# A change to a kernel

A Trainium2 kernel in Tile. Each change is traced through the code before it is run; then its result is given, and at the end why.

## The inputs

From the reference program:

~~~python
D_MODEL = 1024
BATCH = 1
SEQ = 1024
DEPTH = 1
D_SSM = 384
SSM_GROUP = 16
N_SSM_GROUPS = D_SSM // SSM_GROUP
SSM_STATE = 64
POOL_WINDOWS = (2, 4, 8, 16)
N_POOL_GROUPS = len(POOL_WINDOWS)
POOL_GROUP = 64
D_POOL = N_POOL_GROUPS * POOL_GROUP
MAX_WINDOW = max(POOL_WINDOWS)
SGU_HEADS = 6
SGU_HEAD_DIM = 64
D_SGU = SGU_HEADS * SGU_HEAD_DIM
CHUNK = 128
D_MIX = D_SSM + D_POOL + D_SGU
D_IN = D_SSM + D_POOL + 2 * D_SGU
D_FF = ((8 * D_MODEL // 3 + 255) // 256) * 256
EPS = 1e-6
kernel_name = "hybrid_s5_pool_sgu_trunk"
_first_inputs = setup_inputs
_narrow_inputs = setup_inputs
~~~

The reference program's inputs, by name, type and shape:

~~~text
x: float32 [1, 1024, 1024]
g_mix: float32 [1, 1024]
w_in: float32 [1, 1024, 1408]
A_re: float32 [1, 24, 64]
A_im: float32 [1, 24, 64]
log_dt: float32 [1, 24]
B_re: float32 [1, 24, 64, 16]
B_im: float32 [1, 24, 64, 16]
C_re: float32 [1, 24, 16, 64]
C_im: float32 [1, 24, 16, 64]
D_skip: float32 [1, 384]
w_glu: float32 [1, 384, 384]
b_glu: float32 [1, 384]
w_pool: float32 [1, 4, 64, 64]
pool_scale: float32 [1, 256]
sgu_ln_g: float32 [1, 384]
sgu_ln_b: float32 [1, 384]
w_spatial: float32 [1, 6, 128, 128]
b_spatial: float32 [1, 6, 128]
w_out: float32 [1, 1024, 1024]
g_ffn: float32 [1, 1024]
w_gate: float32 [1, 1024, 2816]
w_up: float32 [1, 1024, 2816]
w_down: float32 [1, 2816, 1024]
g_final: float32 [1024]
~~~

## The kernel

This version passes the check below. Parts that the changes do not touch are left out, as marked.

~~~python
import math
from contextlib import ExitStack
import numpy as np
import concourse.bass as bass
import concourse.tile as tile
from concourse import mybir
from concourse._compat import with_exitstack
F32 = mybir.dt.float32
F32R = mybir.dt.float32r
I32 = mybir.dt.int32
AF = mybir.ActivationFunctionType
ALU = mybir.AluOpType
PSUM = bass.MemoryType.PSUM
P = 128
D = 1024
NT = 1024
KD = D // P
DFF = 2816
NF = DFF // P
D_SSM = 384
G = 24
CH = 16
NS = 64
L = 8
EPS = 1e-6
WINDOWS = (2, 4, 8, 16)
NCW, NCR, NCC, NDO, NDR = (int(v) for v in '0,1,6,9,24'.split(","))
N4, N5, NSB, NWO = (int(v) for v in '11,9,4,6'.split(","))
SEQ = '0v1woBu2uuup'
SEQ2 = 'aVYqYYAGb'
KA = [int(c) for c in '567']
KB = [k for k in (3, 4, 0, 1, 2, 5, 6, 7) if k not in KA]
ENG = dict(e.split(":") for e in 'sq:0,wq:001,tc:101,ts:010,m1:101,m2:001,ps:01010,vl:100,ln:0,wl:0,wo:0,vq:000,vv:111,vs:000,t1:0000,t2:0110,T2:0010,T3:0010,T4:0000,gs:1111,fl:0001,cq:0,pw:1,gz:0001,rs:0000,dg:0,am:00,fg:1001,fa:0011'.split(","))
NVT = 2
NWARM = 11
NTAIL = 4
@with_exitstack
def trunk(ctx: ExitStack, tc: tile.TileContext, A, O):
    nc = tc.nc
    V, S, GP, PE, SY = nc.vector, nc.scalar, nc.gpsimd, nc.tensor, nc.sync
    mult, add, sub = ALU.mult, ALU.add, ALU.subtract
    def en(key, i=0, default="0"):
        v = ENG.get(key, default)
        return GP if v[i % len(v)] == "1" else V
    def behind(first, *later):
        for i in later:
            tc.add_manual_dep(i.ins, first.ins.name, mybir.DependencyInfo(mybir.DependencyClass.NoSync, mybir.DependencyReason.DATA), reason="order")
    const = ctx.enter_context(tc.tile_pool(name="const", bufs=1))
    dram = ctx.enter_context(tc.tile_pool(name="dram", bufs=1, space=bass.MemoryType.DRAM))
    sc4, scK, scR = ExitStack(), ExitStack(), ExitStack()
    kst = scK.enter_context(tc.tile_pool(name="kst", bufs=1, side="right"))
    bigp = sc4.enter_context(tc.tile_pool(name="bigp", bufs=1))
    s4 = sc4.enter_context(tc.tile_pool(name="s4", bufs=N4))
    s5 = sc4.enter_context(tc.tile_pool(name="s5", bufs=N5))
    x1d = dram.tile([P, 8, 2, 512], F32, name="x1d")
    actd = dram.tile([NF // 2, 7, P, 512], F32, name="actd")
    td = dram.tile([NF // 2, 4, P, 512], F32, name="td")
    def slot(shape, dt, name):
        return s4.tile(shape, dt, tag="s4", name=name)
    def slot5(shape, dt, name):
        return s5.tile(shape, dt, tag="s5", name=name)
    ident = const.tile([P, P], F32, tag="ident", name="ident")
    ones = const.tile([P, P], F32, tag="ones", name="ones")
    pcol = const.tile([P, 32], F32, tag="pcol", name="pcol")
    ssm = kst.tile([P, 3, G], F32, tag="ssm", name="ssm")
    S.dma_start(pcol, A["pcol"])
    GP.memset(ones, 1.0)
    warm = const.tile([P, 1], F32, tag="warm", name="warm")
# ... lines 69 to 71 left out
    def rsqrt(dst, src, shape, pool, eng):
        bits = pool.tile(shape, I32, tag="rs_i", name="rs_i", bufs=2)
        t = pool.tile(shape, F32, tag="rs_t", name="rs_t", bufs=2)
        vh = pool.tile(shape, F32, tag="rs_v", name="rs_v", bufs=2)
        V.tensor_scalar(bits, src.bitcast(I32), -0.5, float(0x5F3759DF), mult, add)
        eng.tensor_scalar(vh, src, -0.5, None, mult)
        y = bits.bitcast(F32)
        for it in range(3):
            eng.tensor_tensor(t, y, y, mult)
            eng.tensor_tensor(t, t, vh, mult)
            o = dst if it == 2 else y
            eng.scalar_tensor_tensor(o, t, 1.5, y, add, mult)
    def inv_rms(dst, ss, pool, rest=None, e=V):
        bits = pool.tile([P, 1], I32, tag="ir_i", name="ir_i", bufs=3)
        t = pool.tile([P, 1], F32, tag="ir_t", name="ir_t", bufs=3)
        vh = pool.tile([P, 1], F32, tag="ir_v", name="ir_v", bufs=3)
        if rest is None:
            e.tensor_scalar(vh, ss, 0.5 / D, 0.5 * EPS, mult, add)
        else:
            e.tensor_scalar(vh, ss, rest, 0.5 / D, add, mult)
        e.tensor_scalar(bits, vh.bitcast(I32), -0.5, float(0x5F3759DF - 0x400000 - 0x80000000), mult, add)
        y = bits.bitcast(F32)
        for it in range(3):
            e.scalar_tensor_tensor(t, y, vh, y, mult, mult)
            e.scalar_tensor_tensor(dst if it == 2 else y, t, 1.5, y, sub, mult)
    a_re, a_im, ldt = ssm[:, 0], ssm[:, 1], ssm[:, 2]
    def sm(name, dt=F32):
        return kst.tile([P, G], dt, tag="sm_" + name, name="sm_" + name)
    def exp_(dst, x, e):
        k, r, q, s1, s2 = sm("ek"), sm("er"), sm("eq"), sm("es1", I32), sm("es2", I32)
        e.tensor_scalar(x, x, -250.0, 100.0, ALU.max, ALU.min)
# ... lines 103 to 117 left out
    def sincos(sn, cs, th, e):
        k, r, z, h, m, n, t, u = (sm(x) for x in ("sk", "sr", "sz", "sh", "smm", "snn", "st", "su"))
        RND = 12582912.0
# ... lines 121 to 152 left out
    pw = kst.tile([P, 2, 9, G], F32, tag="pw", name="pw")
    pw_r, pw_i = pw[:, 0], pw[:, 1]
    pw_is = kst.tile([P, 8, G], F32, tag="pw_is", name="pw_is")
    mag8 = sm("mag8")
    f_re, f_ims = sm("fre"), sm("fims")
    ecs = kst.tile([P, 8, 2, G], F32, tag="ecs", name="ecs")
    ec, es = ecs[:, :, 0], ecs[:, :, 1]
    def ssm_params():
        e = V
        dt, mag, th = sm("dt"), sm("mag"), sm("th")
        cs, sn = ecs[:, 7, 0], ecs[:, 7, 1]
# ... lines 164 to 188 left out
        t4, u4 = (kst.tile([P, 2, 4, G], F32, tag="pt_" + x, name="pt_" + x) for x in "tu")
# ... lines 190 to 206 left out
    def csquare(e, z, o):
        sq, d = (kst.tile([P, 2, G], F32, tag="q_" + x, name="q_" + x) for x in "sd")
# ... lines 209 to 212 left out
        else:
            e.tensor_tensor(d[:, 1], z[:, 0], z[:, 1], mult)
            e.tensor_scalar(d[:, 1], d[:, 1], 2.0, None, mult)
        e.tensor_tensor(d[:, 0], sq[:, 0], sq[:, 1], sub)
        e.tensor_tensor(n, sq[:, 0], sq[:, 1], add)
        e.tensor_scalar(n, n, -1.0, 2.0, mult, add)
        e.tensor_tensor(o, d, n.unsqueeze(1).to_broadcast([P, 2, G]), mult)
    G8 = 8
    def state_in(i):
# ... lines 222 to 224 left out
        def bb(t):
            return t[:, gs].unsqueeze(2).to_broadcast([P, G8, L, CH])
        def bw(t):
            return t[:, 0:8, gs].rearrange("p t g -> p g t").unsqueeze(3).to_broadcast([P, G8, L, CH])
        V.tensor_tensor(wp, bb(bq[:, 0]), bw(pw_r), mult)
        en('wq', i).tensor_tensor(wq, bb(bq[:, 1]), bw(pw_is), mult)
        V.tensor_tensor(wp, wp, wq, add)
        for q in range(2):
            pw = py(f"wtr{i}{q}")
            for g in range(4):
                PE.transpose(pw[:, g * P:(g + 1) * P], wp[:, q * 4 + g].rearrange("p s c -> p (s c)"), ident)
            S.copy(w[:, q * 4:q * 4 + 4], pw.rearrange("p (g m) -> p g m", g=4))
        return w
    def tables(i):
# ... lines 239 to 241 left out
        gs = slice(i * G8, (i + 1) * G8)
        GP.memset(c[:, :, 0:1], 1.0)
        GP.memset(s[:, :, 0:1], 0.0)
        for q in range(7):
            m = 1 << q
            bc = ec[:, q, gs].unsqueeze(2).to_broadcast([P, G8, m])
            bs = es[:, q, gs].unsqueeze(2).to_broadcast([P, G8, m])
            o = slice(m, 2 * m)
            e, f = en('tc', i), en('ts', i, '1')
            e.tensor_tensor(c[:, :, o], c[:, :, 0:m], bc, mult)
            e.tensor_tensor(tmp[:, :, 0:m], s[:, :, 0:m], bs, mult)
# ... lines 253 to 258 left out
    xhl = [bigp.tile([P, 2, KD // 2, NT], F32R, tag=f"big{i}", name=f"xhl{i}") for i in range(2)]
    def xs(hl, k, c):
        return xhl[k // 4][:, hl, k % 4, c]
    psA = ExitStack()
    ps = psA.enter_context(tc.tile_pool(name="ps", bufs=1, space=PSUM))
    def pm(name, shape=(P, 512)):
        return ps.tile(list(shape), F32, tag="pm", name=name, bufs=4)
    def py(name, shape=(P, 512)):
        return ps.tile(list(shape), F32, tag="py", name=name, bufs=2)
    def px(name, shape=(P, 512)):
        return ps.tile(list(shape), F32, tag="px", name=name, bufs=2)
    scA = ExitStack()
    scV, scO = ExitStack(), ExitStack()
    pv = scV.enter_context(tc.tile_pool(name="pv", bufs=1))
    pa = scA.enter_context(tc.tile_pool(name="pa", bufs=1, side="right"))
    def mm3(out, lh, ll, rh, rl, start, stop):
        PE.matmul(out, lh, rh, start=start, stop=False)
        PE.matmul(out, lh, rl, start=False, stop=False)
        return PE.matmul(out, ll, rh, start=False, stop=stop)
    def load_w(k, c0, n, e, eh=S):
        raw = pa.tile([P, 384], F32, tag="wraw", name=f"wraw{c0}_{k}", bufs=3)
        SY.dma_start(raw[:, :n], A["w_in"][k * P:(k + 1) * P, c0:c0 + n])
        w = pa.tile([P, 2, 384], F32R, tag="w3", name=f"w{c0}_{k}", bufs=8)
        (S.copy if eh is S else eh.tensor_copy)(w[:, 0, :n], raw[:, :n])
        e.tensor_tensor(w[:, 1, :n], raw[:, :n], w[:, 0, :n], sub)
        return w
    wm = py("warm")
    for i in range(NWARM):
        PE.matmul(wm[:, 0:P], ones, ones, start=True, stop=True)
    zap = [(pm if i < 4 else px)(f"za{i}") for i in range(6)]
    sqs = slot([P, NT], F32, "sqs")
    par = slot5([P, 2, G, CH], F32, "parB")
    btmp = slot5([P, 2, G, CH], F32, "btmp")
    for k in range(KD):
        xr = slot([P, NT], F32, f"xr{k}")
        halves = [slice(0, 512), slice(512, NT)] if k == 0 else [slice(0, NT)]
        for q, c in enumerate(halves):
            (S if q else SY).dma_start(xr[:, c], A["xT"][:, k, c])
        w = load_w(k, 0, 384, V, V if k == 0 else S)
        if k == 0:
            S.dma_start(ssm, A["ssm"])
            S.dma_start(ident, A["ident"])
            S.dma_start(par, A["sB"][:, 0:2])
        for c in halves:
            S.activation(xs(0, k, c), xr[:, c], AF.Copy, scale=g_mix[:, k:k + 1])
        for c in halves:
            V.scalar_tensor_tensor(xs(1, k, c), xr[:, c], g_mix[:, k:k + 1], xs(0, k, c), mult, sub)
        if k == 0:
            S.activation(sqs, xr, AF.Square)
        else:
            sq = slot5([P, NT], F32, f"sq{k}")
            S.activation(sq, xr, AF.Square)
            en('sq', k, '1').tensor_tensor(sqs, sqs, sq, add)
        for m in range(3):
            for h in range(2):
                ms, hs = slice(m * P, (m + 1) * P), slice(h * 512, (h + 1) * 512)
                mm3(zap[m * 2 + h], w[:, 0, ms], w[:, 1, ms], xs(0, k, hs), xs(1, k, hs), k == 0, k == KD - 1)
    zdram = dram.tile([D_SSM, 8, P], F32, name="zdram")
    zf = [slot([P, 8, P], F32, f"zf{m}") for m in range(3)]
    def zhalf(m, h):
        return zf[m].rearrange("p s j -> p j s")[:, h * 64:(h + 1) * 64]
    with tc.high_priority():
        for i in range(6):
            S.copy(zhalf(i // 2, i % 2), zap[i].rearrange("p (j s) -> p j s", s=8))
        pq = py("ssq", (P, 8))
        for n in range(8):
            PE.matmul(pq[:, n:n + 1], sqs[:, n * P:(n + 1) * P], ones[:, 0:1], start=True, stop=True)
        rstd = kst.tile([P, 8], F32, tag="rstd", name="rstd")
        msq = kst.tile([P, 8], F32, tag="msq", name="msq")
        V.tensor_scalar(msq, pq, 1.0 / D, EPS, mult, add)
        rsqrt(rstd, msq, [P, 8], const, V)
        dg = slot([P, 8, P], F32, "dg")
        V.tensor_tensor(dg, ident.unsqueeze(1).to_broadcast([P, 8, P]), rstd.unsqueeze(2).to_broadcast([P, 8, P]), mult)
        rsb = slot([P, NT], F32, "rsb")
        spread = []
        for hb in range(2):
            pr = py(f"rsb{hb}")
            for n in range(4):
                spread.append(PE.matmul(pr[:, n * P:(n + 1) * P], ones, dg[:, hb * 4 + n], start=True, stop=True))
            S.copy(rsb[:, hb * 512:(hb + 1) * 512], pr)
        for m in range(3):
            for h in range(2):
# ... lines 341 to 345 left out
    bq = kst.tile([P, 2, G, CH], F32, tag="bq", name="bq")
    def bcc(a):
        return a.unsqueeze(2).to_broadcast([P, G, CH])
# ... lines 349 to 355 left out
    def load_u(i, slot5=slot5):
        u = slot5([P, G8, P], F32, f"u{i}")
        for s in range(8):
            src = zdram[i * P:(i + 1) * P, s].rearrange("(g c) j -> c g j", c=CH)
            (SY if s % 2 else S).dma_start(u[(7 - s) * CH:(8 - s) * CH], src)
        return u
    wsr = slot([P, 6, P], F32, "wsr")
    msk = pa.tile([P, P], F32, tag="msk", name="msk")
# ... lines 364 to 368 left out
    GP.tensor_tensor(wsl, wsr, wsh, sub)
    def swap(dst, src):
        SY.dma_start(dst[0:64], src[64:128])
        S.dma_start(dst[64:128], src[0:64])
# ... lines 373 to 398 left out
    def yt(k, h):
        if (k, h) not in yT:
            yT[k, h] = slot([P, 2, 512], F32R, f"yT{k}_{h}")
        return yT[k, h]
    def z_b():
        wb = [load_w(k, 384, 256, en('wl', k, '1')) for k in range(KD)]
        for m in range(2):
            ub.append(slot([P, NT], F32, f"ub{m}"))
            for h in range(2):
                pz = pm(f"zb{m}{h}")
                for k in range(KD):
                    ms, hs = slice(m * P, (m + 1) * P), slice(h * 512, (h + 1) * 512)
                    mm3(pz, wb[k][:, 0, ms], wb[k][:, 1, ms], xs(0, k, hs), xs(1, k, hs), k == 0, k == KD - 1)
                V.tensor_tensor(ub[m][:, hs], pz, rsb[:, hs], mult)
    wpr = pa.tile([P, 2, P], F32, tag="wpr", name="wpr")
    wph = kst.tile([P, 2, 2, P], F32R, tag="wph", name="wph")
    pinv = kst.tile([P, 2, 16], F32, tag="pinv", name="pinv")
# ... lines 416 to 418 left out
    GP.tensor_tensor(wph[:, 1], wpr, wph[:, 0], sub)
    def shifted_sum(e, dst, src, d, p0):
        e.tensor_tensor(dst[p0:, d:], src[p0:, d:], src[p0:, 0:NT - d], add)
        V.tensor_copy(dst[p0:, 0:d], src[p0:, 0:d])
# ... lines 423 to 444 left out
    lngb = pv.tile([P, 2, 384], F32, tag="lngb", name="lngb")
    S.dma_start(lngb, A["lngb"])
    st6 = kst.tile([P, 8, 6], F32, tag="st6", name="st6")
    mv = kst.tile([P, 8, 2], F32, tag="mv", name="mv")
    lrs = kst.tile([P, 8], F32, tag="lrs", name="lrs")
    wv, wu, mx = [], [], []
    def z_v(b):
# ... lines 452 to 454 left out
        vt = pv.tile([P, 4, 384], F32, tag="vt", name=f"vt{b}", bufs=NVT)
# ... lines 456 to 484 left out
    def z_u(n):
        if not wu:
            wu.extend(load_w(k, 640, 384, en('wl', k, '1')) for k in range(KD))
        pz = pm(f"zu{n}")
# ... lines 489 to 491 left out
        gu = pa.tile([P, 384], F32, tag="gu", name=f"gu{n}", bufs=2)
# ... lines 493 to 503 left out
    def wo_tile(name):
        nonlocal nwt
        nwt += 1
        return (po if (nwt - 1) % 6 < 3 else pb).tile([P, 2, 512], F32R, tag="wo", name=name, bufs=3)
    def load_wo(k, h):
        nonlocal nwo
        nwo += 1
        if nwo <= 3:
            raw = slot5([P, 2, 512], F32, f"oraw{k}_{h}")[:, 0]
        else:
            raw = pb.tile([P, 512], F32, tag="oraw", name=f"oraw{k}_{h}", bufs=2)
        SY.dma_start(raw, A["w_out"][k * P:(k + 1) * P, h * 512:(h + 1) * 512])
        w = wo_tile(f"wo{k}_{h}")
        S.copy(w[:, 0], raw)
        en('wo', k).tensor_tensor(w[:, 1], raw, w[:, 0], sub)
        return w
    un = 0
    for st in SEQ:
# ... lines 522 to 525 left out
        elif st in "vw":
            z_v("vw".index(st))
            if st == "w":
                scV.close()
                po = scO.enter_context(tc.tile_pool(name="po", bufs=1, reuse_waits="tile"))
        elif st == "o":
            wa0 = {k: load_wo(k, 0) for k in KA}
        elif st in "pq":
# ... lines 534 to 540 left out
    pb = scB.enter_context(tc.tile_pool(name="pb", bufs=1, reuse_waits="tile"))
    sb = scB.enter_context(tc.tile_pool(name="sb", bufs=NSB, reuse_waits="tile"))
    def slotb(shape, dt, name):
        return sb.tile(shape, dt, tag="sb", name=name)
    x1 = {}
    def x1v(n, h):
        return x1[n][:, h]
    def out_tile(ks, w, h, n, first):
        pz = pm(f"wo{h}{n}{int(first)}")
        c = slice((n % 4) * P, (n % 4) * P + P)
        for q, k in enumerate(ks):
            y = yt(k, n // 4)
            mm3(pz, y[:, 0, c], y[:, 1, c], w[k][:, 0], w[k][:, 1], q == 0, q == len(ks) - 1)
        V.tensor_tensor(x1v(n, h), pz, x1v(n, h), add)
    def out_part_a(ks, h):
        w = {k: load_wo(k, h) for k in ks} if h else wa0
        for n in range(8):
            if h == 0:
                x1[n] = slot5([P, 2, 512], F32, f"x1_{n}")
                SY.dma_start(x1[n], A["xtok"][:, n].rearrange("p (h d) -> p h d", h=2))
            out_tile(ks, w, h, n, True)
    def out_part_b(ks, after):
        if 2 * len(ks) <= NWO:
            w = [{k: load_wo(k, h) for k in ks} for h in range(2)]
            for n in range(8):
                for h in range(2):
                    out_tile(ks, w[h], h, n, False)
                after(n)
        else:
            for h in range(2):
                w = {k: load_wo(k, h) for k in ks}
                for n in range(8):
                    out_tile(ks, w, h, n, False)
                    if h:
                        after(n)
# ... lines 576 to 579 left out
    bigS = bigp.tile([P, 8192], F32, tag="big0", name="bigS")
# ... lines 581 to 588 left out
            def bc(t):
                return t[:, gs].unsqueeze(2).to_broadcast([P, G8, 9, CH])
            def bw(t):
                return t[:, :, gs].rearrange("p t g -> p g t").unsqueeze(3).to_broadcast([P, G8, 9, CH])
# ... lines 593 to 607 left out
    gT = bigp.tile([P, 3, 2, NT], F32R, tag="big1", name="gT")
# ... lines 609 to 630 left out
    def glu():
        wg = []
        for k in range(3):
            raw = pb.tile([P, 512], F32, tag="oraw", name=f"graw{k}", bufs=2)
            SY.dma_start(raw[:, 0:384], A["w_glu"][k * P:(k + 1) * P])
            w = wo_tile(f"wg{k}")
            S.copy(w[:, 0, 0:384], raw[:, 0:384])
            V.tensor_tensor(w[:, 1, 0:384], raw[:, 0:384], w[:, 0, 0:384], sub)
            wg.append(w)
        for h in range(2):
            hs = slice(h * 512, (h + 1) * 512)
            for m in range(3):
                pz = px(f"glu{h}{m}")
                ms = slice(m * P, (m + 1) * P)
                for k in range(3):
                    mm3(pz, wg[k][:, 0, ms], wg[k][:, 1, ms], gT[:, k, 0, hs], gT[:, k, 1, hs], k == 0, k == 2)
                t = slotb([P, 2, 512], F32, f"glt{h}{m}")
                S.activation(t[:, 0], pz, AF.Sigmoid, bias=b_glu[:, m:m + 1])
                GP.tensor_tensor(t[:, 1], gT[:, m, 0, hs], gT[:, m, 1, hs], add)
                V.tensor_tensor(t[:, 0], t[:, 0], t[:, 1], mult)
                y = yt(m, h)
                S.copy(y[:, 0], t[:, 0])
                V.tensor_tensor(y[:, 1], t[:, 0], y[:, 0], sub)
    wd = A["w_down"].rearrange("(p q r) c -> p q r c", q=2, r=P)
    a, b = slice(0, 512), slice(512, 1024)
    class Rights:
        def __init__(o, k):
            o.p, h = divmod(k, 2)
            o.c, o.n = slice(h * 256, h * 256 + 256), f"{o.p}{h}"
        def load(o, e, first):
            o.r = [tr.tile([P, 2, 256], F32, tag=f"t{q}", name=f"t{q}_{o.n}") for q in range(2)]
            o.x = tr.tile([P, 256], F32, tag="x", name=f"tx_{o.n}")
            for q, r in enumerate(o.r):
                i = e.dma_start(r, wd[o.p, q].rearrange("r (q c) -> r q c", q=2)[:, :, o.c])
                if first is not None:
                    behind(first, i)
        def sums(o, first):
            r0, r1 = o.r
            behind(first, V.tensor_tensor(o.x, r0[:, 1], r1[:, 1], add))
            behind(first, V.tensor_tensor(r0[:, 1], r0[:, 1], r0[:, 0], add))
            V.tensor_tensor(r1[:, 1], r1[:, 1], r0[:, 1], add)
            V.tensor_tensor(r1[:, 0], r1[:, 0], r1[:, 1], add)
        def store(o, e, first):
            r0, r1 = o.r
            for d, t in ((td[o.p, 2, :, o.c], o.x), (td[o.p, 3, :, o.c], r0[:, 1]), (td[o.p, 0:2, :, o.c].rearrange("q r c -> r q c"), r1)):
                i = e.dma_start(d, t)
                if first is not None:
                    behind(first, i)
    yi = 0
    for st in SEQ2:
        if st == "V":
            s5_weights()
        elif st == "Y":
            s5_out(yi)
            yi += 1
        elif st in "aA":
            out_part_a(KA, "aA".index(st))
        elif st in "pq":
            pool_mix("pq".index(st))
        elif st == "G":
            glu()
    bb = [bigp.tile([P, 2, 4, NT], F32R, tag=f"big{1 - i}", name=f"bb{i}") for i in range(2)]
    vec = const
    def ffn_norm(n):
        ffn_norm_(n)
        if n == E0:
            g0.load()
        if n == E1:
            g0.prep("A1")
    def ffn_norm_(n):
        if n == 0:
            gffn.append(slot([P, 2, 512], F32, "gffn"))
            S.dma_start(gffn[0], A["g_ffn"])
        hn = slotb([P, 2, 512], F32, f"hn{n}")
        S.activation(hn, x1[n], AF.Square, accum_out=ssf[:, n:n + 1])
        S.dma_start(x1d[:, n], x1[n])
        V.tensor_tensor(hn, x1[n], gffn[0], mult)
        pv = []
        for h in range(2):
            pt = (py if h else px)(f"h2t{n}{h}")
            for q in range(4):
                PE.transpose(pt[:, q * P:(q + 1) * P], hn[:, h, q * P:(q + 1) * P], ident)
            pv.append(pt.rearrange("p (k t) -> p k t", k=4))
        c = slice(n * P, (n + 1) * P)
        if n < 4:
            for h in range(2):
                S.copy(bb[h][:, 0, :, c], pv[h])
                V.tensor_tensor(bb[h][:, 1, :, c], pv[h], bb[h][:, 0, :, c], sub)
            return
        if n == 4:
            t2r.extend(slot5([P, 2, 512], F32, f"t2r{q}") for q in range(2))
        m = slice((n - 4) * P, (n - 3) * P)
        t1 = slotb([P, 2, 512], F32, f"t1{n}")[:, 0].rearrange("p (k t) -> p k t", k=4)
        V.tensor_tensor(t1, pv[0], bb[0][:, 0, :, m], sub)
        en('t1', n).tensor_tensor(t1, t1, bb[0][:, 1, :, m], sub)
        S.copy(bb[1][:, 0, :, c], pv[1])
        V.tensor_tensor(bb[1][:, 1, :, c], pv[1], bb[1][:, 0, :, c], sub)
        for q in range(2):
            V.tensor_tensor(t2r[q][:, :, m], pv[1][:, 2 * q:2 * q + 2], t1[:, 2 * q:2 * q + 2], sub)
        S.copy(bb[0][:, 0, :, c], t1)
        en('t2', n).tensor_tensor(bb[0][:, 1, :, c], t1, bb[0][:, 0, :, c], sub)
    t2r, gffn = [], []
    ssf = const.tile([P, 8], F32, tag="ssf", name="ssf")
    scK.close()
    crx = scR.enter_context(tc.tile_pool(name="crx", bufs=4, side="right", reuse_waits="tile"))
    def split(src, n, name):
        hi, lo = (slot5([P, NT], F32R, x + name)[:, 0:n] for x in "hl")
        S.copy(hi, src)
        V.tensor_tensor(lo, src, hi, sub)
        return hi, lo
    class Half:
        def __init__(o, p, j):
            o.p, o.j, o.P, o.w, o.left = p, j, {}, {}, [1, 2, 3, 4, 5, 6, 7]
            o.n = f"{p}{j}"
        def load(o):
            o.r = [crx.tile([P, NT], F32, tag="r", name=f"r{q}{o.n}") for q in range(2)]
            for q in (1, 0):
                o.ld = SY.dma_start(o.r[q], A["w_gu"][2 * o.p + q, :, o.j])
            r2 = o.r[1]
            o.add(r2[:, 0:512], r2[:, 512:])
        def add(o, dst, src):
            GP.dma_start(dst, src, accum_op=add)
        def split(o, src, wn):
            hl = slot5([P, NT], F32R, wn + o.n)
            hi, lo = hl[:, 0:512], hl[:, 512:]
            S.copy(hi, src)
            V.tensor_tensor(lo, src, hi, sub)
            o.w[wn] = hi, lo
        def prep(o, wn):
            r1, r2 = o.r
            a, b = slice(0, 512), slice(512, 1024)
            if wn == "A1":
                h, l = split(r1, NT, "a" + o.n)
                o.w["A11"], o.w["A12"] = (h[:, a], l[:, a]), (h[:, b], l[:, b])
            elif wn == "S1":
                o.split(r2[:, a], "S1")
                o.add(r2[:, a], r1[:, a])
            elif wn == "S2":
                o.split(r2[:, a], "S2")
                o.add(r2[:, a], r1[:, b])
                o.add(r1[:, a], A["w_gu"][2 * o.p + 1, :, o.j, a])
            else:
                o.split(dict(S4=r2[:, a], S3=r1[:, a], A22=r2[:, b])[wn], wn)
        def prod(o, i, wn, bn):
            pz = (px if i in (5, 4) else py if i == 3 else pm)(f"p{i}{o.n}")
            h, l = o.w[wn]
            for kt in range(4):
                ks = slice(kt * P, (kt + 1) * P)
                rh, rl = b_op(bn, kt)
                mm3(pz, h[:, ks], l[:, ks], rh, rl, kt == 0, kt == 3)
            o.P[i] = pz
        def step(o, i):
            a, b = slice(0, 512), slice(512, 1024)
            o.prod(i, *{1: ("A11", "B11"), 2: ("A12", "B21"), 5: ("S1", "T1"), 6: ("S2", "T2"), 7: ("S3", "T3"), 4: ("A22", "T4"), 3: ("S4", "B22")}[i])
            if i == 1:
                o.c1, o.c2 = (cc.tile([P, NT], F32, tag="c", name=f"c{q}{o.n}") for q in range(2))
                S.copy(o.c2[:, a], o.P[1])
            elif i == 2:
                o.last = V.tensor_tensor(o.c1[:, a], o.P[2], o.c2[:, a], add)
            elif i == 6:
                V.tensor_tensor(o.c2[:, a], o.c2[:, a], o.P[6], sub)
                V.tensor_tensor(o.c1[:, b], o.c2[:, a], o.P[5], sub)
            elif i == 7:
                V.tensor_tensor(o.c2[:, a], o.P[7], o.c2[:, a], add)
                V.tensor_tensor(o.c2[:, b], o.c2[:, a], o.P[5], sub)
            elif i == 4:
                V.tensor_tensor(o.c2[:, a], o.c2[:, a], o.P[4], sub)
            o.left.remove(i)
            if o.left:
                return
            o.last = V.tensor_tensor(o.c1[:, b], o.P[3], o.c1[:, b], add)
            for c in (o.c1, o.c2):
                V.tensor_tensor(c, c, rsf, mult)
            if o.j == 0:
                S.activation(o.c1, o.c1, AF.Silu)
                S.activation(o.c2, o.c2, AF.Silu, scale=-1.0)
    g0 = Half(0, 0)
    E0, E1 = (int(c) for c in '25')
    out_part_b(KB, ffn_norm)
    scB.close()
    scO.close()
    scC = ExitStack()
    scC.push(scR)
    ct = scC.enter_context(tc.tile_pool(name="ct", bufs=3, reuse_waits="tile"))
    cc = scC.enter_context(tc.tile_pool(name="cc", bufs=NCC, reuse_waits="tile"))
    tr = scC.enter_context(tc.tile_pool(name="tr", bufs=1, reuse_waits="tile"))
    rsf = scC.enter_context(tc.tile_pool(name="cs", bufs=1, reuse_waits="tile")).tile([P, NT], F32, tag="rsf", name="rsf")
    def ffn_rms():
        r8 = const.tile([P, 8], F32, tag="r8", name="r8")
        V.tensor_scalar(r8, ssf, 1.0 / D, EPS, mult, add)
        rsqrt(r8, r8, [P, 8], const, V)
        dg = ct.tile([P, NT], F32, tag="t", name="dgf").rearrange("p (n t) -> p n t", n=8)
        en('dg').tensor_tensor(dg, ident.unsqueeze(1).to_broadcast([P, 8, P]), r8.unsqueeze(2).to_broadcast([P, 8, P]), mult)
        for hb in range(2):
            pr = px(f"rsf{hb}")
            for n in range(4):
                PE.matmul(pr[:, n * P:(n + 1) * P], ones, dg[:, hb * 4 + n], start=True, stop=True)
            S.copy(rsf[:, hb * 512:(hb + 1) * 512], pr)
    tt_ = {}
    def b_op(name, kt):
        if name == "B11":
            return bb[0][:, 0, kt, 0:512], bb[0][:, 1, kt, 0:512]
        if name == "T1":
            return bb[0][:, 0, kt, 512:], bb[0][:, 1, kt, 512:]
        if name == "B21":
            return bb[1][:, 0, kt, 0:512], bb[1][:, 1, kt, 0:512]
        if name == "B22":
            return bb[1][:, 0, kt, 512:], bb[1][:, 1, kt, 512:]
        t = tt_[name, kt]
        return t[:, 0], t[:, 1]
    ntt = 0
    def t_slot(name):
        nonlocal ntt
        ntt += 1
        return slot([P, 2, 512], F32R, name) if ntt <= N4 else ct.tile([P, 2, 512], F32R, tag="t", name=name)
    def t_ops():
        for name in ("T2", "T3", "T4"):
            for kt in range(4):
                t2 = t2r[kt // 2][:, kt % 2]
                e = t_slot(f"{name}_{kt}")
                tt_[name, kt] = e
                eg = en(name, kt).tensor_tensor
                w = t2
                if name == "T3":
                    hi, lo = b_op("B11", kt)
                    if kt % 2 == 0:
                        wt = ct.tile([P, NT], F32, tag="t", name=f"w{name}{kt}")
                    w = wt[:, (kt % 2) * 512:(kt % 2) * 512 + 512]
                    eg(w, t2, hi, sub)
                    eg(w, w, lo, sub)
                elif name == "T4":
                    hi, lo = b_op("B21", kt)
                    eg(w, hi, w, sub)
                    eg(w, w, lo, add)
                S.copy(e[:, 0], w)
                en(name, kt).tensor_tensor(e[:, 1], w, e[:, 0], sub)
    def lefts(p, g, u):
        a, b = slice(0, 512), slice(512, 1024)
        c1, c2, d1, d2 = g.c1, g.c2, u.c1, u.c2
        V.tensor_tensor(c1, c1, d1, mult)
        V.tensor_tensor(c2, c2, d2, mult)
        V.tensor_tensor(d1[:, b], c1[:, a], c1[:, b], add)
        V.tensor_tensor(c1[:, b], c1[:, b], c2[:, b], add)
        V.tensor_tensor(d1[:, a], c1[:, a], c1[:, b], add)
        V.tensor_tensor(d2[:, a], d1[:, a], c2[:, a], add)
        e = GP if p == NF // 2 - 1 else S
        for q, t in ((0, c1), (2, c2), (4, d1)):
            e.dma_start(actd[p, q:q + 2].rearrange("q r c -> r q c"), t.rearrange("r (q c) -> r q c", q=2))
        e.dma_start(actd[p, 6], d2[:, a])
    NH = NF
    H = [g0] + [Half(*divmod(k, 2)) for k in range(1, NH)]
    R = [Rights(k) for k in range(NH)]
    E = NH - 2
    seq = [(k, i) for k in (0, 1) for i in (1, 2, 5, 3)] + [(k, i) for k in (0, 1) for i in (6, 7, 4)]
    seq += [(k, i) for k in range(2, E) for i in (1, 2, 5, 6, 7, 4, 3)]
    seq += [(k, i) for k in (E, E + 1) for i in (1, 2, 5)] + [(k, i) for i in (6, 7, 4, 3) for k in (E, E + 1)]
    use = {1: "A1", 2: "A1", 5: "S1", 6: "S2", 7: "S3", 4: "A22", 3: "S4"}
    preps = []
    for k, i in seq:
        for w in (("S2", "S4") if i == 3 else (use[i],)):
            if (k, w) not in preps:
                preps.append((k, w))
    lastuse = {(k, use[i]): (k, i) for k, i in seq}
    places = [lastuse[kw] for kw in preps for _ in range(2 if kw[1] == "A1" else 1)]
    done, at, made = set(), 0, {0: 0, 1: 0}
    ld = None
    def ahead():
        nonlocal at, ld
        while preps:
            k, w = preps[0]
            n = 2 if w == "A1" else 1
            if any(q >= N5 and places[q - N5] not in done for q in range(at, at + n)):
                return
            preps.pop(0)
            at += n
            if (k, w) != (0, "A1"):
                H[k].prep(w)
            made[k] = made.get(k, 0) + 1
            if made[k] == 6 and k + 2 < NH:
                H[k + 2].load()
                ld = H[k + 2].ld
    def middle(k):
        q, first = (SY, ld) if k < E else (GP, None)
        if k:
            R[k - 1].sums(H[k - 1].last)
            R[k - 1].store(q, first)
        R[k].load(q, first)
        if k > 1 and k % 2 == 0:
            lefts(k // 2 - 1, H[k - 2], H[k - 1])
    H[1].load()
    ld = H[1].ld
    ahead()
    for k, i in seq:
        H[k].step(i)
        done.add((k, i))
        ahead()
        if i == (5 if k > 1 else 6):
            middle(k)
        if (k, i) == (1, 3):
            t_ops()
            ffn_rms()
    lefts(NF // 2 - 1, H[E], H[E + 1])
    R[NH - 1].sums(H[E + 1].last)
    R[NH - 1].store(GP, None)
    psA.close()
    scC.close()
    sc4.close()
    def dpool(name, bufs):
        return ctx.enter_context(tc.tile_pool(name=name, bufs=bufs, reuse_waits="tile"))
    dr, do, dm = dpool("dr", 1), dpool("do", 9), dpool("dm", 1)
    pd = ctx.enter_context(tc.tile_pool(name="pd", bufs=8, space=PSUM, reuse_waits="tile"))
    cs = {}
    for i in range(2):
        for h in range(2):
            cs[i, h] = dm.tile([P, 4, 512], F32, tag=f"c{i}{h}", name=f"c{i}{h}")
    uu = [dm.tile([P, 2, 512], F32, tag=f"uu{n}", name=f"uu{n}") for n in range(4)]
    junk = dm.tile([P, 512], F32, tag="junk", name="junk")
    gfin = dm.tile([P, 2, 512], F32, tag="gfin", name="gfin")
    fss = vec.tile([P, 8, 2], F32, tag="fss", name="fss")
    LEFT = {1: 0, 5: 1, 2: 2, 4: 3, 6: 4, 7: 5, 3: 6}
    def right(i, p):
        if i in (1, 2, 3):
            return wd[p, int(i > 1), :, b if i == 3 else a]
        return td[p, {4: 0, 6: 1, 7: 2, 5: 3}[i]]
    def ops(i, p):
        t = early.pop((i, p))
        tv = t.rearrange("p (q c) -> p q c", q=2)
        h, l = (do.tile([P, 2, 512], F32R, tag="o", name=f"o{y}{i}_{p}") for y in "hl")
        S.copy(h, tv)
        V.tensor_tensor(l, tv, h, sub)
        return [(h[:, q], l[:, q]) for q in range(2)]
    def square(c, ss):
        S.activation(junk, c, AF.Square, accum_out=ss)
    def final_lo():
        ms, r = (vec.tile([P, 4], F32, tag=f"f{x}4", name=f"f{x}4") for x in "mr")
        V.tensor_tensor(ms, fss[:, 0:4, 0], fss[:, 0:4, 1], add)
        V.tensor_scalar(ms, ms, 1.0 / D, EPS, mult, add)
        rsqrt(r, ms, [P, 4], vec, V)
        for n in range(4):
            o, rn = uu[n], r[:, n:n + 1]
            for h in range(2):
                if ENG.get("fl", "0011")[n] == "1":
                    S.activation(o[:, h], cs[0, h][:, n], AF.Copy, scale=rn)
                    GP.tensor_tensor(o[:, h], o[:, h], gfin[:, h], mult)
                else:
                    V.scalar_tensor_tensor(o[:, h], cs[0, h][:, n], rn, gfin[:, h], mult, mult)
            (SY if n % 2 else S).dma_start(O["out"][:, n], o)
    def final_hi(n):
        o = uu[n]
        r = vec.tile([P, 1], F32, tag="rr", name=f"fr{n}", bufs=3)
        if en('fg', n, '1111') is GP:
            GP.tensor_tensor(o[:, 0], cs[1, 0][:, n], gfin[:, 0], mult)
        inv_rms(r, fss[:, 4 + n, 0:1], vec, fss[:, 4 + n, 1:2], en('fh', n, '0000'))
        S.activation(o[:, 1], cs[1, 1][:, n], AF.Copy, scale=r)
        if n == 3:
            S.dma_start(O["out"][:, 4 + n, 512:], o[:, 1])
        if en('fg', n, '1111') is GP:
            if en('fa', n, '0000') is GP:
                S.activation(o[:, 0], o[:, 0], AF.Copy, scale=r)
            else:
                V.tensor_scalar(o[:, 0], o[:, 0], r, None, mult)
        else:
            V.scalar_tensor_tensor(o[:, 0], cs[1, 0][:, n], r, gfin[:, 0], mult, mult)
        if n == 3:
            SY.dma_start(O["out"][:, 4 + n, 0:512], o[:, 0])
        else:
            SY.dma_start(O["out"][:, 4 + n], o.rearrange("p h d -> p (h d)"))
    SLOTS = (15, 14, 13, 12, 11, 10, 9, 8, 26, 22, 19, 18, 25, 21, 17, 16, 24, 23, 20, 7, 6, 5, 4, 3, 2, 1, 0)
    ORDER = (1, 2, 5, 6, 3, 7, 4)
    NP = NF // 2
# ... lines 1001 to 1003 left out
    for v in range(len(SLOTS)):
        i, p = place[v]
        early[i, p] = dr.tile([P, NT], F32, tag=f"r{v}", name=f"d{i}_{p}")
    for m, (i, p) in enumerate(todo):
        if m >= len(SLOTS):
            early[i, p] = dr.tile([P, NT], F32, tag=f"r{SLOTS[m % len(SLOTS)]}", name=f"d{i}_{p}")
# ... lines 1010 to 1015 left out
    def acc(c, x, op=add):
        V.tensor_tensor(c, c, x, op)
# ... lines 1018 to 1045 left out
    for i in ORDER:
        pz = [pd.tile([P, 512], F32, tag="pd", name=f"q{i}{n}") for n in range(4)]
# ... lines 1048 to 1098 left out
    are, aim = i["A_re"][0].T, i["A_im"][0].T
# ... lines 1100 to 1106 left out
def unlayout(o):
    return np.ascontiguousarray(np.asarray(o).transpose(1, 0, 2).reshape(1, NT, D))
def kernel(**inputs):
    import concourse.bacc as _bacc
    from concourse.bass_utils import run_bass_kernel_spmd as _run
    nc = _bacc.Bacc("TRN2", target_bir_lowering=False, num_devices=1)
    arrays = layout({k: np.asarray(v) for k, v in inputs.items()})
    A = {k: nc.dram_tensor(f"in_{k}", v.shape, mybir.dt.from_np(v.dtype), kind="ExternalInput").ap() for k, v in arrays.items()}
    O = {"out": nc.dram_tensor("out_0_dram", (P, 8, D), F32, kind="ExternalOutput").ap()}
    with tile.TileContext(nc, schedule_with_timeline_sim=True) as tc:
        trunk(tc, A, O)
    r = _run(nc, [{f"in_{k}": v for k, v in arrays.items()}], core_ids=[0])
    return unlayout(r.results[0]["out_0_dram"])
~~~

## The check

Each version is built for the chip and then run in the instruction-level simulator with its race detector on. The run must end, and the outputs must be finite and agree with the reference within bounds. A version can fail by a data race, a semaphore race, a deadlock, NaN or inf, wrong values, a read of memory that it has not written, or a refusal by the build. The simulator fills memory that was never written with NaN and refuses most reads of bytes that still belong to an earlier tile. Tile gives a tile its slot at its first write; tiles of one tag take their slots in the order in which the code first writes them, while other ready work may be reordered; a deadlock over slots is found when the kernel is built.

## Change 1, to the kernel above

~~~diff
--- before.py
+++ after.py
@@ -271,10 +271,10 @@
     scV, scO = ExitStack(), ExitStack()
     pv = scV.enter_context(tc.tile_pool(name="pv", bufs=1))
     pa = scA.enter_context(tc.tile_pool(name="pa", bufs=1, side="right"))
-    def mm3(out, lh, ll, rh, rl, start, stop):
-        PE.matmul(out, lh, rh, start=start, stop=False)
-        PE.matmul(out, lh, rl, start=False, stop=False)
-        return PE.matmul(out, ll, rh, start=False, stop=stop)
+    def mm3(out, lh, ll, rh, rl, start, stop, more=False):
+        PE.matmul(out, lh, rh, start=start, stop=False, skip_group_check=more)
+        PE.matmul(out, lh, rl, start=False, stop=False, skip_group_check=more)
+        return PE.matmul(out, ll, rh, start=False, stop=stop, skip_group_check=more)
     def load_w(k, c0, n, e, eh=S):
         raw = pa.tile([P, 384], F32, tag="wraw", name=f"wraw{c0}_{k}", bufs=3)
         SY.dma_start(raw[:, :n], A["w_in"][k * P:(k + 1) * P, c0:c0 + n])
@@ -695,8 +695,11 @@
         ffn_norm_(n)
         if n == E0:
             g0.load()
+            g1.load()
         if n == E1:
             g0.prep("A1")
+        if n == 7:
+            g1.prep("A1")
     def ffn_norm_(n):
         if n == 0:
             gffn.append(slot([P, 2, 512], F32, "gffn"))
@@ -704,7 +707,9 @@
         hn = slotb([P, 2, 512], F32, f"hn{n}")
         S.activation(hn, x1[n], AF.Square, accum_out=ssf[:, n:n + 1])
         S.dma_start(x1d[:, n], x1[n])
-        V.tensor_tensor(hn, x1[n], gffn[0], mult)
+        r = const.tile([P, 1], F32, tag="r1", name=f"r1_{n}", bufs=3)
+        inv_rms(r, ssf[:, n:n + 1], const)
+        V.scalar_tensor_tensor(hn, x1[n], r, gffn[0], mult, mult)
         pv = []
         for h in range(2):
             pt = (py if h else px)(f"h2t{n}{h}")
@@ -739,17 +744,14 @@
         V.tensor_tensor(lo, src, hi, sub)
         return hi, lo
     class Half:
-        def __init__(o, p, j):
-            o.p, o.j, o.P, o.w, o.left = p, j, {}, {}, [1, 2, 3, 4, 5, 6, 7]
+        def __init__(o, p, j, late, gate=None):
+            o.p, o.j, o.P, o.w, o.late, o.gate = p, j, {}, {}, late, gate
             o.n = f"{p}{j}"
+            o.raw = False
         def load(o):
             o.r = [crx.tile([P, NT], F32, tag="r", name=f"r{q}{o.n}") for q in range(2)]
-            for q in (1, 0):
+            for q in (0, 1):
                 o.ld = SY.dma_start(o.r[q], A["w_gu"][2 * o.p + q, :, o.j])
-            r2 = o.r[1]
-            o.add(r2[:, 0:512], r2[:, 512:])
-        def add(o, dst, src):
-            GP.dma_start(dst, src, accum_op=add)
         def split(o, src, wn):
             hl = slot5([P, NT], F32R, wn + o.n)
             hi, lo = hl[:, 0:512], hl[:, 512:]
@@ -762,49 +764,75 @@
             if wn == "A1":
                 h, l = split(r1, NT, "a" + o.n)
                 o.w["A11"], o.w["A12"] = (h[:, a], l[:, a]), (h[:, b], l[:, b])
-            elif wn == "S1":
-                o.split(r2[:, a], "S1")
-                o.add(r2[:, a], r1[:, a])
-            elif wn == "S2":
-                o.split(r2[:, a], "S2")
-                o.add(r2[:, a], r1[:, b])
-                o.add(r1[:, a], A["w_gu"][2 * o.p + 1, :, o.j, a])
-            else:
-                o.split(dict(S4=r2[:, a], S3=r1[:, a], A22=r2[:, b])[wn], wn)
+                return
+            if not o.raw:
+                o.raw = True
+                o.s2 = tr.tile([P, 512], F32, tag="s2", name=f"s2{o.n}", bufs=2)
+                V.tensor_tensor(r1[:, a], r1[:, a], r2[:, a], sub)
+                V.tensor_tensor(o.s2, r2[:, b], r1[:, a], sub)
+                V.tensor_tensor(r1[:, b], r1[:, b], o.s2, sub)
+            if wn == "S1":
+                V.tensor_tensor(r2[:, a], r2[:, a], r2[:, b], add)
+            o.split(dict(S1=r2[:, a], S2=o.s2, S3=r1[:, a], S4=r1[:, b], A22=r2[:, b])[wn], wn)
         def prod(o, i, wn, bn):
-            pz = (px if i in (5, 4) else py if i == 3 else pm)(f"p{i}{o.n}")
+            bank = {2: "Z", 7: "Y", 4: "Y", 6: "Y" if o.late else "X"}.get(i, "X")
+            first = bank not in o.P
+            if first:
+                o.P[bank] = (px if o.j else py)(f"y{o.n}") if bank == "Y" else pm(f"{bank}{o.n}")
+            pz = o.P[bank]
             h, l = o.w[wn]
             for kt in range(4):
                 ks = slice(kt * P, (kt + 1) * P)
                 rh, rl = b_op(bn, kt)
-                mm3(pz, h[:, ks], l[:, ks], rh, rl, kt == 0, kt == 3)
-            o.P[i] = pz
+                mm3(pz, h[:, ks], l[:, ks], rh, rl, first and kt == 0, kt == 3, bank in "XY")
+            return pz
+        def fin(o, q, s):
+            t = o.c[q][:, s]
+            if o.j == 0:
+                S.activation(t, t, AF.Silu)
+            else:
+                g = o.gate.c[q][:, s]
+                if q:
+                    V.scalar_tensor_tensor(g, g, -1.0, t, mult, mult)
+                else:
+                    V.tensor_tensor(g, g, t, mult)
+        def sum(o, q, s, pz):
+            t = o.c[q][:, s]
+            o.last = V.tensor_tensor(t, pz, t, add)
+            o.fin(q, s)
         def step(o, i):
             a, b = slice(0, 512), slice(512, 1024)
-            o.prod(i, *{1: ("A11", "B11"), 2: ("A12", "B21"), 5: ("S1", "T1"), 6: ("S2", "T2"), 7: ("S3", "T3"), 4: ("A22", "T4"), 3: ("S4", "B22")}[i])
+            pz = o.prod(i, *{1: ("A11", "B11"), 2: ("A12", "B21"), 5: ("S1", "T1"), 6: ("S2", "T2"), 7: ("S3", "T3"), 4: ("A22", "T4"), 3: ("S4", "B22")}[i])
             if i == 1:
-                o.c1, o.c2 = (cc.tile([P, NT], F32, tag="c", name=f"c{q}{o.n}") for q in range(2))
-                S.copy(o.c2[:, a], o.P[1])
-            elif i == 2:
-                o.last = V.tensor_tensor(o.c1[:, a], o.P[2], o.c2[:, a], add)
-            elif i == 6:
-                V.tensor_tensor(o.c2[:, a], o.c2[:, a], o.P[6], sub)
-                V.tensor_tensor(o.c1[:, b], o.c2[:, a], o.P[5], sub)
-            elif i == 7:
-                V.tensor_tensor(o.c2[:, a], o.P[7], o.c2[:, a], add)
-                V.tensor_tensor(o.c2[:, b], o.c2[:, a], o.P[5], sub)
-            elif i == 4:
-                V.tensor_tensor(o.c2[:, a], o.c2[:, a], o.P[4], sub)
-            o.left.remove(i)
-            if o.left:
-                return
-            o.last = V.tensor_tensor(o.c1[:, b], o.P[3], o.c1[:, b], add)
-            for c in (o.c1, o.c2):
-                V.tensor_tensor(c, c, rsf, mult)
-            if o.j == 0:
-                S.activation(o.c1, o.c1, AF.Silu)
-                S.activation(o.c2, o.c2, AF.Silu, scale=-1.0)
-    g0 = Half(0, 0)
+                o.c = [cc.tile([P, NT], F32, tag="c", name=f"c{q}{o.n}") for q in range(2)]
+            c1, c2 = o.c
+            if o.late:
+                if i == 1:
+                    S.copy(c2[:, a], pz)
+                elif i == 2:
+                    o.last = V.tensor_tensor(c1[:, a], pz, c2[:, a], add)
+                    o.fin(0, a)
+                elif i == 5:
+                    S.copy(c2[:, b], pz)
+                elif i in (6, 3):
+                    if o.raw == "both":
+                        o.sum(0, b, pz)
+                    else:
+                        S.copy(c1[:, b], pz)
+                        o.raw = "both"
+                else:
+                    o.sum(1, b if i == 7 else a, pz)
+            elif i in (1, 6, 7):
+                S.copy({1: c1[:, a], 6: c2[:, a], 7: c2[:, b]}[i], pz)
+            elif i in (2, 5, 4):
+                o.sum(*{2: (0, a), 5: (1, b), 4: (1, a)}[i], pz)
+            elif o.j == 0:
+                S.activation(c1[:, b], pz, AF.Silu)
+            else:
+                g = o.gate.c[0][:, b]
+                o.last = V.tensor_tensor(g, pz, g, mult)
+    g0 = Half(0, 0, True)
+    g1 = Half(0, 1, True, g0)
     E0, E1 = (int(c) for c in '25')
     out_part_b(KB, ffn_norm)
     scB.close()
@@ -814,18 +842,6 @@
     ct = scC.enter_context(tc.tile_pool(name="ct", bufs=3, reuse_waits="tile"))
     cc = scC.enter_context(tc.tile_pool(name="cc", bufs=NCC, reuse_waits="tile"))
     tr = scC.enter_context(tc.tile_pool(name="tr", bufs=1, reuse_waits="tile"))
-    rsf = scC.enter_context(tc.tile_pool(name="cs", bufs=1, reuse_waits="tile")).tile([P, NT], F32, tag="rsf", name="rsf")
-    def ffn_rms():
-        r8 = const.tile([P, 8], F32, tag="r8", name="r8")
-        V.tensor_scalar(r8, ssf, 1.0 / D, EPS, mult, add)
-        rsqrt(r8, r8, [P, 8], const, V)
-        dg = ct.tile([P, NT], F32, tag="t", name="dgf").rearrange("p (n t) -> p n t", n=8)
-        en('dg').tensor_tensor(dg, ident.unsqueeze(1).to_broadcast([P, 8, P]), r8.unsqueeze(2).to_broadcast([P, 8, P]), mult)
-        for hb in range(2):
-            pr = px(f"rsf{hb}")
-            for n in range(4):
-                PE.matmul(pr[:, n * P:(n + 1) * P], ones, dg[:, hb * 4 + n], start=True, stop=True)
-            S.copy(rsf[:, hb * 512:(hb + 1) * 512], pr)
     tt_ = {}
     def b_op(name, kt):
         if name == "B11":
@@ -866,9 +882,7 @@
                 en(name, kt).tensor_tensor(e[:, 1], w, e[:, 0], sub)
     def lefts(p, g, u):
         a, b = slice(0, 512), slice(512, 1024)
-        c1, c2, d1, d2 = g.c1, g.c2, u.c1, u.c2
-        V.tensor_tensor(c1, c1, d1, mult)
-        V.tensor_tensor(c2, c2, d2, mult)
+        c1, c2, d1, d2 = *g.c, *u.c
         V.tensor_tensor(d1[:, b], c1[:, a], c1[:, b], add)
         V.tensor_tensor(c1[:, b], c1[:, b], c2[:, b], add)
         V.tensor_tensor(d1[:, a], c1[:, a], c1[:, b], add)
@@ -878,21 +892,22 @@
             e.dma_start(actd[p, q:q + 2].rearrange("q r c -> r q c"), t.rearrange("r (q c) -> r q c", q=2))
         e.dma_start(actd[p, 6], d2[:, a])
     NH = NF
-    H = [g0] + [Half(*divmod(k, 2)) for k in range(1, NH)]
+    E = NH - 2
+    H = [g0, g1]
+    for k in range(2, NH):
+        H.append(Half(*divmod(k, 2), k >= E, H[k - 1] if k % 2 else None))
     R = [Rights(k) for k in range(NH)]
-    E = NH - 2
-    seq = [(k, i) for k in (0, 1) for i in (1, 2, 5, 3)] + [(k, i) for k in (0, 1) for i in (6, 7, 4)]
-    seq += [(k, i) for k in range(2, E) for i in (1, 2, 5, 6, 7, 4, 3)]
+    seq = [(k, i) for k in (0, 1) for i in (1, 2)] + [(k, i) for i in (5, 3, 6, 7, 4) for k in (0, 1)]
+    seq += [(k, i) for k in range(2, E) for i in (1, 2, 6, 7, 5, 4, 3)]
     seq += [(k, i) for k in (E, E + 1) for i in (1, 2, 5)] + [(k, i) for i in (6, 7, 4, 3) for k in (E, E + 1)]
     use = {1: "A1", 2: "A1", 5: "S1", 6: "S2", 7: "S3", 4: "A22", 3: "S4"}
     preps = []
     for k, i in seq:
-        for w in (("S2", "S4") if i == 3 else (use[i],)):
-            if (k, w) not in preps:
-                preps.append((k, w))
+        if (k, use[i]) not in preps:
+            preps.append((k, use[i]))
     lastuse = {(k, use[i]): (k, i) for k, i in seq}
-    places = [lastuse[kw] for kw in preps for _ in range(2 if kw[1] == "A1" else 1)]
-    done, at, made = set(), 0, {0: 0, 1: 0}
+    places = ["t2r"] * 2 + [lastuse[kw] for kw in preps for _ in range(2 if kw[1] == "A1" else 1)]
+    done, at, made = set(), 2, {0: 0, 1: 0}
     ld = None
     def ahead():
         nonlocal at, ld
@@ -903,7 +918,7 @@
                 return
             preps.pop(0)
             at += n
-            if (k, w) != (0, "A1"):
+            if w != "A1" or k > 1:
                 H[k].prep(w)
             made[k] = made.get(k, 0) + 1
             if made[k] == 6 and k + 2 < NH:
@@ -917,18 +932,17 @@
         R[k].load(q, first)
         if k > 1 and k % 2 == 0:
             lefts(k // 2 - 1, H[k - 2], H[k - 1])
-    H[1].load()
     ld = H[1].ld
     ahead()
     for k, i in seq:
         H[k].step(i)
         done.add((k, i))
+        if (k, i) == (1, 2):
+            t_ops()
+            done.add("t2r")
         ahead()
-        if i == (5 if k > 1 else 6):
+        if i == (5 if k >= E else 6):
             middle(k)
-        if (k, i) == (1, 3):
-            t_ops()
-            ffn_rms()
     lefts(NF // 2 - 1, H[E], H[E + 1])
     R[NH - 1].sums(H[E + 1].last)
     R[NH - 1].store(GP, None)
~~~

### Trace

1. Hunks, in order.
- `mm3`: new `more`, passed as `skip_group_check`.
- `ffn_norm`: `g1.load()` at n=2, `g1.prep("A1")` at n=7; touches `crx` tag r (4 bufs) and s5.
- `ffn_norm_`: new tile `r1` in `const`; `hn` is scaled by the token's inverse RMS.
- `Half`: accumulate-DMAs removed; sums made on V; new `tr` tag `s2` (2 bufs); products share PSUM banks X, Z, Y; `c1`/`c2` become the list `c`; `fin` folds the gate product in.
- `rsf`, `ffn_rms` and pool `cs` removed.
- `lefts`: its two products removed.
- Schedule: new `seq`, `preps`, `places`, `at=2`; `t_ops` moves to (1, 2); the `middle` trigger changes.

2. Names. `g1` is bound before `out_part_b(KB, ffn_norm)` calls `ffn_norm`. Inside `prep`, `split(r1, NT, ...)` resolves to the outer function, since class scope is not searched. `tr` is bound after `out_part_b`, but both early preps are "A1", which returns before `o.s2 = tr.tile`. `g.c`/`u.c` replace every printed `.c1`. Closed.

3. Normalisation. Does `r` exist before `hn` is formed? `S.activation(..., accum_out=ssf[:, n:n + 1])` writes `ssf`; `inv_rms` reads it on V and then `scalar_tensor_tensor` reads `r`; all are tile accesses, so Tile adds the waits. The Trainium skill's VectorE page warns that a same-engine read of a fresh [P,1] scalar goes stale without a semaphore; Tile emits that wait for a tracked RAW. Sign: the magic constant gives a negative start, and `(t-1.5)*y` flips the sign three times, ending positive. B is now normalised before the products, so dropping `mult` by `rsf` is consistent; T1..T4 are linear in it. `x1d` still stores the raw `x1`.

4. Signs of the weight sums. Previously w2 was used as -A2 (S2 = w21+w22+w11, then `scale=-1.0`). Now A2 = w2: `r1a - r2a` = S3 = A11-A21; `s2 = r2b - r1a` = A22-A11+A21 = S2; `r1b - s2` = A12-S2 = S4; S1 = r2a+r2b. Is r2a changed before S3 reads it? The `if not o.raw` block precedes the S1 add. Is r1 changed before A1 reads it? A1 is first in `preps` for every k, and runs at n=5 and n=7 for 0 and 1. A22 is r2b, never written. Closed.

5. Products, k=2 (not late; order 1,2,6,7,5,4,3). X=P1, c1a=P1. Z=P2, c1a=P1+P2=C11. X=P1+P6, c2a=U2. Y=P7, c2b=P7. X=U2+P5, c2b=U2+P5+P7=C22. `T4` is coded as B21-T2, the negative of the usual one, so Y=P7-P4 and c2a=U2+P7-P4=C21. X+P3=C12. All positive.

6. Late, k=0 (1,2,5,3,6,7,4). c2a=P1; c1a=C11; X=P1+P5 into c2b; X+P3 copied into c1b with `raw="both"`; Y=P6, so c1b=C12; Y=P6+P7, c2b=C22; Y-P4, c2a=C21. For k=20 (6 before 3): c1b=P6, then X=P1+P5+P3 adds to it: C12. "both" stays truthy, so the raw block does not rerun.

7. Gate products. j=1 reads `o.gate.c[q][:, s]` after the gate's own `Silu`: (0,i) precedes (1,i) in every interleaved group, and k-1 finishes before k otherwise. The q=1 factor -1.0 gives -silu(g2)*u2; earlier it was silu(-c2)*d2 with d2 = -up2, the same sign. `lefts` therefore sees the old values. The half `c1b` of an ordinary j=1 is never written before `lefts` writes `d1[:, b]`, and nobody reads it earlier.

8. PSUM. Does a read between products break the accumulation? `start` is true only for `first and kt == 0`; later products use start=False with bits set. The PSUM page says that only TensorE changes `has_written` and allows a synchronised read of a partial sum; Tile orders PE's next write after the copy. Each X/Y output fills its own bank. Tags: pm needs X and Z for two halves, 4 of 4; py and px have one Y each per half. At (2,1) X00 was last read at (1,3)'s predecessor (0,3), so a slot is free; Z00 went at (0,2). Does the check object to reopening a stopped group? X and Y pass the skip flag from their first product. V ops take one PSUM input each. Closed.

9. s5 slots, N5=9. Indices: t2r 0-1, A1(0) 2-3, A1(1) 4-5, S1(0) 6, S1(1) 7, S4(0) 8. The first `ahead` stops at 9, S4(1), because "t2r" is not done. After (1,2), `t_ops` last reads t2r and then `done.add("t2r")`; 9..14 follow, and 15 waits for (0,5). (0,5), (1,5), (0,3), (1,3) all have their operands. A middle trip: A1(2) is 16-17 and needs places 7, 8 = (1,5), (0,3), used before (2,1). The list is in use order, so a needed entry never trails. The x1 tiles are last read by n=7, before the A1(1) tiles: at n=4, x1_0..3 are free for t2r.

10. crx. Four tiles for g0, g1. `made[0]==6` at A22(0), index 14, after all the reads of r00 and r10, so `H[2].load` finds two releases. Nonlate k ends with S4, likewise. `g1.load()` on SY is traced after every `load_wo` of `out_part_b` (10 > NWO=6, so the else branch, h=1).

11. s2, cc, ct. s2(2) is first written after S2(0) and S2(1) have been prepared: 2 bufs suffice. cc has 6: H0,H1,H2, then `lefts` at (2,6) precedes (3,1); H18,H19,H20, then `middle(20)` at (20,5) precedes (21,1). ct: two `wt` plus T4_3 = 3 of 3, with `dgf` gone.

12. `behind`. `H[k-1].last` exists at each `middle`: at (1,6), H[0].last is set by (0,6); at (21,5), by (20,2). `ld` is traced before each use. The deps point to earlier instructions, so by themselves they close no cycle.

13. Space. s4 45056 + s5 36864 + bigp 65536 + ct 12288 + cc 24576 + crx 16384 + tr 5120+4096 = 209920 bytes; before, 5120 + cs 4096: the same. The page's usable memory is about 208 KiB, leaving about 2,900 for `const`; the printed const tiles make about 2 KiB, and r1 adds about 96 bytes while r8 (32) leaves. It fits by roughly 1 KiB; the left-out lines could hold a const tile, but the growth is tens of bytes.

14. The riskiest new access is the evacuation of X between accumulated products; `first and kt == 0` with Tile's bank ordering closes it. The slot bookkeeping closes through `["t2r"] * 2` and `at = 2`. No fault was found; the forecast is a pass, with residual doubt on the narrow space margin and on reopened groups.

Verdict before the run: it passes the check (chance of passing: 85 in 100).

### Result

The version passed the check. It also gave the right result on a Trainium2 chip.

## Why change 1 passed

A near version deadlocked:

~~~text
DeadlockException: Deadlock detected!
Tile r010_3288 (needed by I-3290, InstDMACopy from kernel.py::754) is waiting for a slot of tag 'r' of pool 'crx' (bufs=4); all of that tag's slots are held by r000_2850, r001_2854, r100_2851, r101_2855.
Tile s201_3143 (needed by I-3145, InstTensorTensor from kernel.py::772) is waiting for a slot of tag 's2' of pool 'tr' (bufs=1); all of that tag's slots are held by s200_3135.
If the tiles on a line above must be live at the same time, raise bufs= for their tag or give some of them another tag.
  line 1130, in kernel: with tile.TileContext(nc, schedule_with_timeline_sim=True) as tc:
~~~

From that version to this one:

~~~diff
--- before.py
+++ after.py
@@ -272,8 +272,8 @@
     pv = scV.enter_context(tc.tile_pool(name="pv", bufs=1))
     pa = scA.enter_context(tc.tile_pool(name="pa", bufs=1, side="right"))
-    def mm3(out, lh, ll, rh, rl, start, stop):
-        PE.matmul(out, lh, rh, start=start, stop=False)
-        PE.matmul(out, lh, rl, start=False, stop=False)
-        return PE.matmul(out, ll, rh, start=False, stop=stop)
+    def mm3(out, lh, ll, rh, rl, start, stop, more=False):
+        PE.matmul(out, lh, rh, start=start, stop=False, skip_group_check=more)
+        PE.matmul(out, lh, rl, start=False, stop=False, skip_group_check=more)
+        return PE.matmul(out, ll, rh, start=False, stop=stop, skip_group_check=more)
     def load_w(k, c0, n, e, eh=S):
         raw = pa.tile([P, 384], F32, tag="wraw", name=f"wraw{c0}_{k}", bufs=3)
@@ -768,5 +768,5 @@
             if not o.raw:
                 o.raw = True
-                o.s2 = tr.tile([P, 512], F32, tag="s2", name=f"s2{o.n}")
+                o.s2 = tr.tile([P, 512], F32, tag="s2", name=f"s2{o.n}", bufs=2)
                 V.tensor_tensor(r1[:, a], r1[:, a], r2[:, a], sub)
                 V.tensor_tensor(o.s2, r2[:, b], r1[:, a], sub)
@@ -785,5 +785,5 @@
                 ks = slice(kt * P, (kt + 1) * P)
                 rh, rl = b_op(bn, kt)
-                mm3(pz, h[:, ks], l[:, ks], rh, rl, first and kt == 0, kt == 3)
+                mm3(pz, h[:, ks], l[:, ks], rh, rl, first and kt == 0, kt == 3, bank in "XY")
             return pz
         def fin(o, q, s):
~~~

The tightest place is tag `s2`. For halves 0 and 1 the preps run S1(0), S1(1), S4(0), S4(1), S2(0), S2(1). The first non-A1 prep of each half writes `o.s2`, so `s200` and `s201` are both live until S2(0) has been split. `bufs=2` holds both. When half 2 first writes its own tile, both have been read.

With `bufs=1` the message shows `s201_3143` waiting while `s200_3135` holds the slot. `s200` is last read by the S2(0) split. That split's s5 tile (place 10) must follow S4(1)'s (place 9) in first-write order. S4(1) splits `r1[:, b]` after `V.tensor_tensor(r1[:, b], r1[:, b], o.s2, sub)`, which needs `s201`. That closes the cycle. The deciding rule is the stated Tile rule on slots and first-write order; the message names the two tiles.

The `crx` line follows from it: `r010` needs a slot from half 0 or 1, whose later splits stand behind the same cycle.

By the code, halves 20 and 21 also prepare both S1 before S2, but there both S4 come after both S2, and the S1(21) split does not need its `s2` tile, so this cycle does not close and two slots are not forced there; one slot there was not run. In the middle S2 is prepared straight after the raw sums, where one would do. The passing version also gave the right result on a chip.

The trace in hindsight. The forecast was right. Step 11 decided it: "2 bufs suffice" rests on the order of `s2(2)` after S2(0) and S2(1), and the prep list confirms that. It did not say that one buffer would deadlock, nor follow `s2` through halves 20 and 21; by the code two suffice there as well. Step 14 ranked the PSUM evacuation above this slot. The recounts agree: places 0 to 17, 209920 bytes, about 2,900 left, cc 6 of 6, ct 3 of 3. The result settles the doubts on the space margin and on reopened groups. Step 13 allowed for left-out const tiles.

To carry over. When a reordered prep list creates a scratch tile at one prep and last reads it at a later one, count how many halves start before the first is released, and check whether that release sits behind another tag's first-write order.
